# Input-load batching, square-sum timing and tail block order in the first projection's loop

A Trainium2 kernel in Tile, reviewed for correctness before it was run.

## The reference

~~~python
import math
import jax, jax.numpy as jnp
from jax import lax
import numpy as np
D_MODEL = 2048
BATCH = 1
SEQ = 256
DEPTH = 1
HEAD_DIM = 64
N_MIXERS = 4
GROUP_WIDTH = D_MODEL // N_MIXERS
N_HEADS = GROUP_WIDTH // HEAD_DIM
NSA_KV_HEADS = 2
NSA_GQA = N_HEADS // NSA_KV_HEADS
CMP_LEN = 32
CMP_STRIDE = 16
SLC_LEN = 64
SLC_TOP = 16
WINDOW = 512
FORCE_BONUS = 1.0e3
N_BUCKETS = 32
MAX_DISTANCE = 1024
CONV_W = 3
CHUNK = 128
Q_BLOCK = 128
D_FF = -(-8 * D_MODEL // (3 * 256)) * 256
NEG_INF = -1.0e30
A_Q_COLS = N_HEADS * HEAD_DIM
A_KV_COLS = 6 * NSA_KV_HEADS * HEAD_DIM
A_GATE_COLS = 3 * N_HEADS
B_COLS = 3 * GROUP_WIDTH
C_COLS = 2 * GROUP_WIDTH
D_COLS = 3 * GROUP_WIDTH
SPLIT_POINTS = (A_Q_COLS, A_Q_COLS + A_KV_COLS, A_Q_COLS + A_KV_COLS + A_GATE_COLS, A_Q_COLS + A_KV_COLS + A_GATE_COLS + B_COLS, A_Q_COLS + A_KV_COLS + A_GATE_COLS + B_COLS + C_COLS)
W_IN_COLS = SPLIT_POINTS[-1] + D_COLS
kernel_name = 'hybrid_nsa_conv_sgu_stickbreak'
def rms_norm(x, g, eps=1e-6):
    xf = x.astype(jnp.float32)
    y = xf * lax.rsqrt(jnp.mean(xf * xf, axis=-1, keepdims=True) + eps)
    return (y * g.astype(jnp.float32)).astype(x.dtype)
def layer_norm_noaffine(x, eps=1e-5):
    xf = x.astype(jnp.float32)
    mu = jnp.mean(xf, axis=-1, keepdims=True)
    var = jnp.mean(jnp.square(xf - mu), axis=-1, keepdims=True)
    return ((xf - mu) * lax.rsqrt(var + eps)).astype(x.dtype)
def gelu(x):
    return jax.nn.gelu(x, approximate=True)
def rel_bucket(dist):
    n = jnp.maximum(dist, 0)
    max_exact = N_BUCKETS // 2
    nf = jnp.maximum(n, 1).astype(jnp.float32)
    large = max_exact + (jnp.log(nf / max_exact) / math.log(MAX_DISTANCE / max_exact) * (N_BUCKETS - max_exact)).astype(jnp.int32)
    large = jnp.minimum(large, N_BUCKETS - 1)
    return jnp.where(n < max_exact, n, large)
def rel_bias_heads(dist, table):
    b = table[rel_bucket(dist)].astype(jnp.float32)
    b = jnp.moveaxis(b, -1, 0)
    return b.reshape(NSA_KV_HEADS, NSA_GQA, *dist.shape)
def masked_softmax(s, mask):
    s = jnp.where(mask, s, NEG_INF)
    p = jax.nn.softmax(s, axis=-1)
    return jnp.where(mask, p, 0.0)
def cmp_slc_overlap(n_cmp, n_slc):
    c0 = np.arange(n_cmp)[:, None] * CMP_STRIDE
    s0 = np.arange(n_slc)[None, :] * SLC_LEN
    ov = np.minimum(c0 + CMP_LEN, s0 + SLC_LEN) - np.maximum(c0, s0)
    return (np.maximum(ov, 0) / CMP_LEN).astype(np.float32)
def nsa_attention(q, k_c, v_c, k_s, v_s, k_w, v_w, gates, q_gain, k_gain, cmp_pos, cmp_w1, cmp_w2, rel_table):
    B, T = q.shape[0], q.shape[1]
    G, R, Dh = NSA_KV_HEADS, NSA_GQA, HEAD_DIM
    scale = Dh ** -0.5
    q = rms_norm(q, q_gain).reshape(B, T, G, R, Dh)
    k_s = rms_norm(k_s, k_gain)
    k_w = rms_norm(k_w, k_gain)
    t_pos = jnp.arange(T, dtype=jnp.int32)
    n_cmp = (T - CMP_LEN) // CMP_STRIDE + 1
    blk = np.arange(n_cmp)[:, None] * CMP_STRIDE + np.arange(CMP_LEN)[None, :]
    def compress(z, i):
        zb = z[:, blk] + cmp_pos[i][None, None, :, None, :]
        zb = zb.transpose(0, 1, 3, 2, 4).reshape(B, n_cmp, G, CMP_LEN * Dh)
        return gelu(zb @ cmp_w1[i]) @ cmp_w2[i]
    kc = rms_norm(compress(k_c, 0), k_gain)
    vc = compress(v_c, 1)
    cmp_end = jnp.asarray(blk[:, -1], jnp.int32)
    dist_c = t_pos[:, None] - cmp_end[None, :]
    s_c = jnp.einsum('btgrd,bngd->bgrtn', q, kc).astype(jnp.float32) * scale + rel_bias_heads(dist_c, rel_table)
    p_c = masked_softmax(s_c, dist_c >= 0)
    o_cmp = jnp.einsum('bgrtn,bngd->btgrd', p_c.astype(vc.dtype), vc)
    n_slc = T // SLC_LEN
    top = min(SLC_TOP, n_slc)
    imp = jnp.einsum('bgrtn,nj->bgtj', p_c, jnp.asarray(cmp_slc_overlap(n_cmp, n_slc)))
    j_idx = jnp.arange(n_slc, dtype=jnp.int32)
    cur = t_pos // SLC_LEN
    valid = (j_idx[None, :] * SLC_LEN) <= t_pos[:, None]
    forced = (j_idx[None, :] == 0) | (j_idx[None, :] == cur[:, None]) | (j_idx[None, :] == cur[:, None] - 1)
    score = jnp.where(valid, imp + jnp.where(forced, FORCE_BONUS, 0.0), NEG_INF)
    _, sel = lax.top_k(score, top)
    ks_blk = k_s.reshape(B, n_slc, SLC_LEN, G, Dh).transpose(0, 3, 1, 2, 4)
    vs_blk = v_s.reshape(B, n_slc, SLC_LEN, G, Dh).transpose(0, 3, 1, 2, 4)
    pad = ((0, 0), (WINDOW, 0), (0, 0), (0, 0))
    kw_pad = jnp.pad(k_w, pad)
    vw_pad = jnp.pad(v_w, pad)
    table_g = rel_table.reshape(N_BUCKETS, G, R)
    g_idx = jnp.arange(G)[None, :, None, None, None]
    gather_blocks = jax.vmap(jax.vmap(lambda blocks, ix: blocks[ix]))
    win_len = WINDOW + Q_BLOCK
    def block_fn(qb):
        qs = qb * Q_BLOCK
        qt = qs + jnp.arange(Q_BLOCK, dtype=jnp.int32)
        qblk = lax.dynamic_slice_in_dim(q, qs, Q_BLOCK, axis=1)
        ix = lax.dynamic_slice_in_dim(sel, qs, Q_BLOCK, axis=2)
        ksel = gather_blocks(ks_blk, ix)
        vsel = gather_blocks(vs_blk, ix)
        kpos = ix[..., None] * SLC_LEN + jnp.arange(SLC_LEN, dtype=jnp.int32)
        d_s = qt[None, None, :, None, None] - kpos
        b_s = jnp.moveaxis(table_g[rel_bucket(d_s), g_idx].astype(jnp.float32), -1, 2)
        s_s = jnp.einsum('btgrd,bgtkld->bgrtkl', qblk, ksel).astype(jnp.float32) * scale + b_s
        shp = s_s.shape
        p_s = masked_softmax(s_s.reshape(B, G, R, Q_BLOCK, -1), (d_s >= 0).reshape(B, G, 1, Q_BLOCK, -1)).reshape(shp)
        o_s = jnp.einsum('bgrtkl,bgtkld->btgrd', p_s.astype(vsel.dtype), vsel)
        kw = lax.dynamic_slice_in_dim(kw_pad, qs, win_len, axis=1)
        vw = lax.dynamic_slice_in_dim(vw_pad, qs, win_len, axis=1)
        kp = qs - WINDOW + jnp.arange(win_len, dtype=jnp.int32)
        d_w = qt[:, None] - kp[None, :]
        m_w = (d_w >= 0) & (d_w < WINDOW) & (kp[None, :] >= 0)
        s_w = jnp.einsum('btgrd,bsgd->bgrts', qblk, kw).astype(jnp.float32) * scale + rel_bias_heads(d_w, rel_table)
        p_w = masked_softmax(s_w, m_w)
        o_w = jnp.einsum('bgrts,bsgd->btgrd', p_w.astype(vw.dtype), vw)
        return o_s, o_w
    o_slc, o_win = lax.map(block_fn, jnp.arange(T // Q_BLOCK, dtype=jnp.int32))
    o_slc = jnp.moveaxis(o_slc, 0, 1).reshape(B, T, G, R, Dh)
    o_win = jnp.moveaxis(o_win, 0, 1).reshape(B, T, G, R, Dh)
    g = jax.nn.sigmoid(gates.astype(jnp.float32)).astype(q.dtype).reshape(B, T, G, R, 3)
    o = g[..., 0:1] * o_cmp + g[..., 1:2] * o_slc + g[..., 2:3] * o_win
    return o.reshape(B, T, G * R * Dh)
def short_conv_mixer(cols, conv_w):
    b_gate, c_gate, h = jnp.split(cols, 3, axis=-1)
    z = c_gate * h
    T = z.shape[1]
    zp = jnp.pad(z, ((0, 0), (CONV_W - 1, 0), (0, 0)))
    y = conv_w[0] * zp[:, 0:T]
    for i in range(1, CONV_W):
        y = y + conv_w[i] * zp[:, i:i + T]
    return b_gate * y
def spatial_gating_mixer(cols, sgu_w, sgu_b):
    B, T = cols.shape[0], cols.shape[1]
    u, v = jnp.split(gelu(cols), 2, axis=-1)
    v = layer_norm_noaffine(v).reshape(B, T // CHUNK, CHUNK, N_HEADS, HEAD_DIM)
    w = sgu_w * jnp.asarray(np.tril(np.ones((CHUNK, CHUNK), np.float32)), sgu_w.dtype)
    s = jnp.einsum('hpq,bcqhe->bcphe', w, v) + sgu_b.T[None, None, :, :, None]
    return u * s.reshape(B, T, GROUP_WIDTH)
def stick_breaking_attention(q, k, v):
    B, T, H, Dh = q.shape
    scale = Dh ** -0.5
    outs = []
    for qb in range(T // Q_BLOCK):
        qs, qe = qb * Q_BLOCK, (qb + 1) * Q_BLOCK
        z = jnp.einsum('bthd,bshd->bhts', q[:, qs:qe], k[:, :qe]).astype(jnp.float32) * scale
        mask = jnp.asarray(np.arange(qe)[None, :] < np.arange(qs, qe)[:, None])
        log_beta = jax.nn.log_sigmoid(z)
        log_1m = jnp.where(mask, log_beta - z, 0.0)
        tail = lax.cumsum(log_1m, axis=3, reverse=True) - log_1m
        a = jnp.where(mask, jnp.exp(log_beta + tail), 0.0)
        outs.append(jnp.einsum('bhts,bshd->bthd', a.astype(v.dtype), v[:, :qe]))
    return jnp.concatenate(outs, axis=1).reshape(B, T, H * Dh)
def setup_inputs(seed: int = 0) -> dict:
    key = jax.random.key(seed)
    ks = jax.random.split(key, 18)
    f32 = jnp.float32
    def nrm(k, shape, scale):
        return jax.random.normal(k, shape, f32) * scale
    res_scale = (2 * DEPTH) ** -0.5
    return {
        'x': nrm(ks[0], (BATCH, SEQ, D_MODEL), 1.0),
        'w_in': nrm(ks[1], (DEPTH, D_MODEL, W_IN_COLS), D_MODEL ** -0.5),
        'w_out': nrm(ks[2], (DEPTH, D_MODEL, D_MODEL), D_MODEL ** -0.5 * res_scale),
        'norm_mix': 1.0 + nrm(ks[3], (DEPTH, D_MODEL), 0.05),
        'norm_ffn': 1.0 + nrm(ks[4], (DEPTH, D_MODEL), 0.05),
        'q_gain': 1.0 + nrm(ks[5], (DEPTH, HEAD_DIM), 0.05),
        'k_gain': 1.0 + nrm(ks[6], (DEPTH, HEAD_DIM), 0.05),
        'cmp_pos': nrm(ks[7], (DEPTH, 2, CMP_LEN, HEAD_DIM), 0.1),
        'cmp_w1': nrm(ks[8], (DEPTH, 2, CMP_LEN * HEAD_DIM, HEAD_DIM), (CMP_LEN * HEAD_DIM) ** -0.5),
        'cmp_w2': nrm(ks[9], (DEPTH, 2, HEAD_DIM, HEAD_DIM), HEAD_DIM ** -0.5),
        'rel_table': nrm(ks[10], (N_BUCKETS, N_HEADS), 0.5),
        'conv_w': nrm(ks[11], (DEPTH, CONV_W, GROUP_WIDTH), CONV_W ** -0.5),
        'sgu_w': nrm(ks[12], (DEPTH, N_HEADS, CHUNK, CHUNK), CHUNK ** -0.5),
        'sgu_b': 1.0 + nrm(ks[13], (DEPTH, N_HEADS, CHUNK), 0.1),
        'group_gain': 1.0 + nrm(ks[14], (DEPTH, D_MODEL), 0.05),
        'w_ffn_gate': nrm(ks[15], (DEPTH, D_MODEL, D_FF), D_MODEL ** -0.5),
        'w_ffn_up': nrm(ks[16], (DEPTH, D_MODEL, D_FF), D_MODEL ** -0.5),
        'w_ffn_down': nrm(ks[17], (DEPTH, D_FF, D_MODEL), D_FF ** -0.5 * res_scale),
    }
def reference(x, w_in, w_out, norm_mix, norm_ffn, q_gain, k_gain, cmp_pos, cmp_w1, cmp_w2, rel_table, conv_w, sgu_w, sgu_b, group_gain, w_ffn_gate, w_ffn_up, w_ffn_down):
    B, T = x.shape[0], x.shape[1]
    for l in range(DEPTH):
        h = rms_norm(x, norm_mix[l])
        proj = h @ w_in[l]
        a_q, a_kv, a_g, b_cols, c_cols, d_cols = jnp.split(proj, SPLIT_POINTS, axis=-1)
        kv = a_kv.reshape(B, T, 6, NSA_KV_HEADS, HEAD_DIM)
        o_a = nsa_attention(a_q.reshape(B, T, N_HEADS, HEAD_DIM), kv[:, :, 0], kv[:, :, 1], kv[:, :, 2], kv[:, :, 3], kv[:, :, 4], kv[:, :, 5], a_g.reshape(B, T, N_HEADS, 3), q_gain[l], k_gain[l], cmp_pos[l], cmp_w1[l], cmp_w2[l], rel_table)
        o_b = short_conv_mixer(b_cols, conv_w[l])
        o_c = spatial_gating_mixer(c_cols, sgu_w[l], sgu_b[l])
        dq, dk, dv = jnp.split(d_cols, 3, axis=-1)
        o_d = stick_breaking_attention(dq.reshape(B, T, N_HEADS, HEAD_DIM), dk.reshape(B, T, N_HEADS, HEAD_DIM), dv.reshape(B, T, N_HEADS, HEAD_DIM))
        mixed = jnp.stack([o_a, o_b, o_c, o_d], axis=2)
        mixed = rms_norm(mixed, group_gain[l].reshape(N_MIXERS, GROUP_WIDTH))
        x = x + mixed.reshape(B, T, D_MODEL) @ w_out[l]
        h = rms_norm(x, norm_ffn[l])
        x = x + (jax.nn.silu(h @ w_ffn_gate[l]) * (h @ w_ffn_up[l])) @ w_ffn_down[l]
    return x
_drawn_inputs = setup_inputs
def setup_inputs(seed=0):
    import zlib
    import numpy as np
    out = dict(_drawn_inputs(seed))
    spreads = {}
    factors = {'q_gain': 5.058, 'k_gain': 4.855}
    for name, (base, spread) in spreads.items():
        noise = np.random.default_rng([zlib.crc32(name.encode()), seed]).standard_normal(out[name].shape)
        drawn = base * np.exp(spread * noise) if base else spread * noise
        out[name] = __import__('jax').numpy.asarray(drawn.astype(out[name].dtype))
    for name, factor in factors.items():
        out[name] = (out[name] * factor).astype(out[name].dtype)
    return out
~~~

## The kernel before

This version passed the check below.

Parts that the change does not touch are left out, as marked.

~~~python
from contextlib import ExitStack
import concourse.bass as bass
import concourse.tile as tile
from concourse import mybir
from concourse.masks import make_identity
from concourse._compat import with_exitstack
F32 = mybir.dt.float32
F32R = mybir.dt.float32r
BF16 = mybir.dt.bfloat16
AF = mybir.ActivationFunctionType
ALU = mybir.AluOpType
AX = mybir.AxisListType
PSUM = bass.MemoryType.PSUM
DRAM = bass.MemoryType.DRAM
P = 128
T = 256
D_MODEL = 2048
KT = D_MODEL // P
GW = 512
D_FF = 5632
NFF = D_FF // GW
FKT = D_FF // P
NEG = -1.0e30
NCMP = 15
GELU_C = 0.7978845608028654
GRAN = 2
NWARM = 5
NBIG = 8
NHALF = 4
NACC = 4
BUCKET_STARTS = [0, 1, 2, 3, 4, 5, 6, 7, 8, 9, 10, 11, 12, 13, 14, 15, 16, 21, 27, 35, 46, 59, 77,
                 99, 128, 166, 216]
C_Q, C_KV, C_B, C_C, C_D = 0, 512, 1304, 2840, 3864
class Blocks:
    def __init__(self):
        self.tiles = {}
    def __getitem__(self, ix):
        p, kt, f = ix
        return self.tiles[kt // 4][p, kt % 4, f]
@with_exitstack
def trunk(ctx: ExitStack, tc: tile.TileContext, x, w_in, w_out, norm_mix, norm_ffn, q_gain, k_gain,
          cmp_pos, cmp_w1, cmp_w2, rel_table, conv_w, sgu_w, sgu_b, group_gain, w_gate, w_up, w_down,
          onehot, out):
    nc = tc.nc
    const = ctx.enter_context(tc.tile_pool(name="const", bufs=1))
    wpool = ctx.enter_context(tc.tile_pool(name="wpool", bufs=3))
    acc = ctx.enter_context(tc.tile_pool(name="acc", bufs=NACC, space=PSUM))
    misc = ctx.enter_context(tc.tile_pool(name="misc", bufs=8 - NACC, space=PSUM))
    hpool = ctx.enter_context(tc.tile_pool(name="hpool", bufs=1))
    dram = ctx.enter_context(tc.tile_pool(name="dram", bufs=1, space=DRAM))
    xs = const.tile([P, 2, D_MODEL], F32, name="xs")
    xv = x.rearrange("(t p) d -> p t d", p=P)
    nc.sync.dma_start(xs[:, :, 0:P], xv[:, :, 0:P])
    nm = const.tile([16, P], F32, name="nm")
    nc.scalar.dma_start(nm, norm_mix.rearrange("(a b) -> a b", b=P))
    nc.scalar.preload_act_table_set("natural_log_exp_and_others")
    ident = const.tile([P, P], F32, name="ident")
    make_identity(nc, ident)
    mhalf = const.tile([P, 16], F32, name="mhalf")
    nc.gpsimd.memset(mhalf, -0.5)
    one = const.tile([P, 1], F32, name="one")
    nc.gpsimd.memset(one, 1.0)
    sm = const.tile([86, P], F32, name="sm")
    nc.gpsimd.dma_start(sm[0:16, :], norm_ffn.rearrange("(a b) -> a b", b=P))
    for half in range(2):
        nc.gpsimd.dma_start(sm[16:20, half * 64:half * 64 + 64],
                            group_gain[half * 256:half * 256 + 256].rearrange("(a b) -> a b", b=64))
    nc.gpsimd.dma_start(sm[20:32, :], group_gain[512:].rearrange("(a b) -> a b", b=P))
    nc.gpsimd.dma_start(sm[32:44, :], conv_w.rearrange("i (a b) -> (i a) b", b=P))
    nc.gpsimd.dma_start(sm[44:76, :], cmp_pos.rearrange("i (j l) d -> (i j) (l d)", l=2))
    nc.gpsimd.dma_start(sm[76:84, :], sgu_b)
    for half in range(2):
        nc.gpsimd.dma_start(sm[84:85, half * 64:half * 64 + 64], q_gain[None, :])
        nc.gpsimd.dma_start(sm[85:86, half * 64:half * 64 + 64], k_gain[None, :])
    tab = const.tile([32, 8], F32, name="tab")
    nc.gpsimd.dma_start(tab, rel_table)
    warm = misc.tile([P, GW], F32, name="ps")
    ones = const.tile([P, P], F32, name="ones")
    nc.vector.memset(ones, 1.0)
    gmix = const.tile([P, 16], F32, name="gmix")
    def keep_busy(n):
        for _ in range(n):
            nc.tensor.matmul(warm[:, :P], ones, ones, start=True, stop=True)
    with tc.manual_schedule(engines={mybir.EngineType.PE}):
        keep_busy(NWARM)
        ps = misc.tile([P, GW], F32, name="ps")
        nc.tensor.transpose(ps[:, :16], nm, ident[:16, :16])
        keep_busy(1)
    nc.vector.tensor_copy(gmix, ps[:, :16])
    def rstd(pool, ss, n, count, eps, name):
        r = pool.tile([ss.shape[0], n], F32, name=name)
        nc.gpsimd.tensor_scalar(r, ss, 1.0 / count, eps, op0=ALU.mult, op1=ALU.add)
        nc.gpsimd.tensor_tensor(r, r, mhalf[:ss.shape[0], :n], op=ALU.pow)
        return r
    def split_T(hi, lo, kt, srcs, gain):
        p = misc.tile([P, GW], F32, name="ps")
        for t in range(2):
            nc.tensor.transpose(p[:, t * P:(t + 1) * P], srcs[t], ident)
        g = gain[:, kt:kt + 1]
        nc.scalar.activation(hi[:, kt, :], p[:, :T], AF.Copy, scale=g)
        nc.vector.scalar_tensor_tensor(lo[:, kt, :], p[:, :T], g, hi[:, kt, :].bitcast(F32),
                                       op0=ALU.mult, op1=ALU.subtract)
    def fetch(w, c0, n, k0, step=GRAN, between=None):
        raw = wpool.tile([P, GRAN, GW], F32, name="raw", bufs=6)
        if w is w_out and k0 < 4:
            for g in range(2):
                nc.sync.dma_start(raw[g * 64:g * 64 + 64, :, :n],
                                  w[g * 256 + k0 * 64:g * 256 + (k0 + GRAN) * 64, c0:c0 + n]
                                  .rearrange("(a p) c -> p a c", p=64))
            return raw
        wv = w[k0 * P:(k0 + GRAN) * P, c0:c0 + n].rearrange("(a p) c -> p a c", p=P)
        for i in range(0, GRAN, step):
            nc.sync.dma_start(raw[:, i:i + step, :n], wv[:, i:i + step, :])
            if between is not None and i == 0:
                between()
        return raw
    def parts(raw, n, step=GRAN, between=None):
        wh = wpool.tile([P, GRAN, GW], F32R, name="wh")
        wl = wpool.tile([P, GRAN, GW], F32R, name="wl")
        for i in range(0, GRAN, step):
            ii = slice(i, i + step)
            nc.scalar.activation(wh[:, ii, :n], raw[:, ii, :n], AF.Copy)
            nc.vector.tensor_tensor(wl[:, ii, :n], raw[:, ii, :n], wh[:, ii, :n].bitcast(F32),
                                    op=ALU.subtract)
            if between is not None and i == 0:
                between()
        return wh, wl
    def product(w, c0, n, hi, lo, nkt, order=None, mids=()):
        a = [acc.tile([P, GW], F32, name="acc") for _ in range(2)]
        order = list(order or range(0, nkt, GRAN))
        for g, k0 in enumerate(order):
            wh, wl = parts(fetch(w, c0, n, k0), n)
            for t in range(2):
                for i in range(GRAN):
                    kt = k0 + i
                    h, l = hi[:, kt, t * P:(t + 1) * P], lo[:, kt, t * P:(t + 1) * P]
                    first = g == 0 and i == 0
                    last = g == len(order) - 1 and i == GRAN - 1
                    nc.tensor.matmul(a[t][:, :n], h, wh[:, i, :n], start=first, stop=False)
                    nc.tensor.matmul(a[t][:, :n], h, wl[:, i, :n], start=False, stop=False)
                    nc.tensor.matmul(a[t][:, :n], l, wh[:, i, :n], start=False, stop=last)
            yield
            if 0 < g <= len(mids) and mids[g - 1] is not None:
                mids[g - 1]()
        return a
    ss2 = const.tile([P, 2, 4], F32, name="ss2")
    def residual(c, a):
        for t in range(2):
            xc = xs[:, t, c * GW:(c + 1) * GW]
            nc.vector.tensor_tensor(xc, a[t], xc, op=ALU.add)
            junk = const.tile([P, GW], BF16, name="junk2", tag="junk2")
            nc.scalar.activation(junk, xc, AF.Square, accum_out=ss2[:, t, c:c + 1])
    def run(gen):
        while True:
            try:
                next(gen)
            except StopIteration as e:
                return e.value
    h1h = hpool.tile([P, KT, T], F32R, name="h1h", tag="hh")
    h1l = hpool.tile([P, KT, T], F32R, name="h1l", tag="hl")
    def load_x(k0, n=GRAN):
        c = slice(k0 * P, (k0 + n) * P)
        nc.sync.dma_start(xs[:, :, c], xv[:, :, c])
    def input_x(k0, n=GRAN):
        for kt in range(k0, k0 + n):
            split_T(h1h, h1l, kt, [xs[:, t, kt * P:(kt + 1) * P] for t in range(2)], gmix)
    mpool = ctx.enter_context(ExitStack())
    mp = mpool.enter_context(tc.tile_pool(name="mp", bufs=1))
    mh, ml = Blocks(), Blocks()
    def slot(k, name, shape=(P, 2, GW), dtype=F32):
        return mp.tile(list(shape), dtype, name=name, tag=f"m{k}")
    ss1 = const.tile([P, 2, 2], F32, name="ss1")
    sq = slot(0, "sq", (P, D_MODEL // 2), BF16)
    def square_x(t, half):
        nc.scalar.activation(sq, xs[:, t, half * 1024:half * 1024 + 1024], AF.Square,
                             accum_out=ss1[:, t, half:half + 1])
    def fetch_wide(w, c0, kt, between=None):
        raw = wpool.tile([P, GRAN, GW], F32, name="raw", bufs=6)
        wv = w[kt * P:(kt + 1) * P, c0:c0 + 2 * GW].rearrange("p (a c) -> p a c", c=GW)
        if between is None:
            nc.sync.dma_start(raw, wv)
        else:
            for i in range(2):
                nc.sync.dma_start(raw[:, i, :], wv[:, i, :])
                if i == 1:
                    between()
        return raw
    def first_products(w, c0):
        a = [acc.tile([P, GW], F32, name="acc") for _ in range(4)]
        def block(kt, c, wh, wl):
            for j, (s, w_) in enumerate(((h1h, wh), (h1h, wl), (h1l, wh))):
                for t in range(2):
                    nc.tensor.matmul(a[2 * c + t], s[:, kt, t * P:(t + 1) * P], w_[:, c, :],
                                     start=(kt, j) == (0, 0), stop=(kt, j) == (KT - 1, 2))
        raw = fetch_wide(w, c0, 0, lambda: load_x(1, 1))
        now = parts(raw, GW, 1, lambda: input_x(0, 1))
        keep_busy(1)
        for kt in range(KT):
            more = kt + 1 < KT
            if more:
                if kt > 0 and kt % 2 == 1:
                    load_x(kt + 1)
                raw = fetch_wide(w, c0, kt + 1, (lambda: None) if kt == 0 else None)
            block(kt, 0, *now)
            if kt == 0:
                block(kt, 1, *now)
            if more:
                coming = parts(raw, GW, 1 if kt == 0 else GRAN)
                input_x(kt + 1, 1)
            if kt in (9, 10, 13, 14):
                square_x((kt + 1) % 2, kt // 12)
            if 0 < kt < KT - 2:
                block(kt, 1, *now)
            if kt == KT - 1:
                block(kt - 1, 1, *last)
                block(kt, 1, *now)
            if more:
                last, now = now, coming
        return a
    ctx.enter_context(tc.manual_schedule(engines={mybir.EngineType.PE}))
    with tc.manual_schedule(engines={mybir.EngineType.Activation, mybir.EngineType.DVE}):
        aq = first_products(w_in, C_Q)
    smT = const.tile([P, 86], F32, name="smT")
    ps = misc.tile([P, GW], F32, name="ps")
    nc.tensor.transpose(ps[:, :86], sm, ident[:86, :86])
    nc.vector.tensor_copy(smT, ps[:, :86])
    gffn, ggain = smT[:, 0:16], smT[:, 16:32]
    convT = smT[:, 32:44]
    posT = smT[:, 44:76]
    sgubT = smT[:, 76:84]
    gk = smT[:, 85:86]
    gq8 = const.tile([P, 1], F32, name="gq8")
    nc.vector.tensor_scalar(gq8, smT[:, 84:85], 0.125, None, op0=ALU.mult)
    def mixed(group, k):
        mh.tiles[group] = slot(k, f"mh{group}", (P, 4, T), F32R)
        ml.tiles[group] = slot(k + 1, f"ml{group}", (P, 4, T), F32R)
    with tc.tile_pool(name="mix", bufs=1) as mix:
        ssx = mix.tile([P, 2], F32, name="ssx")
        nc.gpsimd.tensor_tensor(ssx, ss1[:, :, 0], ss1[:, :, 1], op=ALU.add)
        rs1 = rstd(mix, ssx, 2, D_MODEL, 1e-6, "rs1")
        rs8 = mix.tile([P, 2], F32, name="rs8")
        nc.gpsimd.tensor_scalar(rs8, rs1, 0.125, 0.0, op0=ALU.mult, op1=ALU.add)
        def big(name):
            return mix.tile([P, 2, GW], F32, name=name, tag="big", bufs=NBIG)
        def evacuate(a, name, n=GW, scale=None, dst=None):
            dst = big(name) if dst is None else dst
            for t in range(2):
                nc.scalar.activation(dst[:, t, :n], a[t][:, :n], AF.Copy,
                                     scale=(rs1 if scale is None else scale)[:, t:t + 1])
            return dst
        def group_norm(o):
            s = mix.tile([P, 2], F32, name="gss", bufs=2)
            junk = mix.tile([P, GW], F32, name="junk", tag="half", bufs=NHALF)
            for t in range(2):
                nc.scalar.activation(junk, o[:, t, :], AF.Square, accum_out=s[:, t:t + 1])
            r = rstd(mix, s, 2, GW, 1e-6, "grs")
            for t in range(2):
                nc.vector.tensor_scalar(o[:, t, :], o[:, t, :], r[:, t:t + 1], None, op0=ALU.mult)
        def group_T(o, group, k, kts):
            if kts[0] == 0:
                mixed(group, k)
            for kt in kts:
                split_T(mh, ml, group * 4 + kt, [o[:, t, kt * P:(kt + 1) * P] for t in range(2)], ggain)
        oh = mix.tile([32, 256], F32, name="oh", tag="quarter", bufs=2)
        nc.gpsimd.dma_start(oh, onehot)
        cps = misc.tile([P, GW], F32, name="ps")
        nc.tensor.matmul(cps[:8, :256], tab, oh, start=True, stop=True)
        csb = mix.tile([8, 384], F32, name="csb", tag="half", bufs=NHALF)
        nc.vector.tensor_copy(csb[:, :256], cps[:8, :256])
        nc.vector.memset(csb[:, 256:], NEG)
        cdr = dram.tile([8, 384], F32, name="cdr")
        nc.gpsimd.dma_start(cdr, csb)
        cdr2 = dram.tile([P, 8, 384], F32, name="cdr2")
        nc.gpsimd.dma_start(cdr2, cdr[None, :, :].to_broadcast([P, 8, 384]))
        tb = mix.tile([P, 8, 256], F32, name="tb")
        nc.gpsimd.dma_start(tb, bass.AP(tensor=cdr2.tensor, offset=cdr2.offset + 127,
                                        ap=[[8 * 384 - 1, P], [384, 8], [1, 256]]))
        qs = evacuate(aq[:2], "qs", dst=slot(2, "qs"))
        qq = slot(1, "qq")
        nc.vector.tensor_tensor(qq, qs, qs, op=ALU.mult)
        ssq = mix.tile([P, 16], F32, name="ssq")
        nc.vector.tensor_reduce(ssq, qq.rearrange("p t (h d) -> p (t h) d", d=64), AX.X, ALU.add)
        rsq = rstd(mix, ssq, 16, 64, 1e-6, "rsq")
        qn = slot(3, "qn")
        for t in range(2):
            nc.vector.tensor_tensor(
                qn[:, t, :].rearrange("p (r g d) -> p g r d", g=2, d=64),
                qs[:, t, :].rearrange("p (g r d) -> p g r d", g=2, d=64),
                rsq[:, t * 8:(t + 1) * 8].rearrange("p (g r) -> p g r", g=2)[:, :, :, None]
                .to_broadcast([P, 2, 4, 64]), op=ALU.mult)
        qT = mix.tile([P, 4, T], F32, name="qT", tag="big", bufs=NBIG)
        def queries_T():
            for c in range(2):
                p = misc.tile([P, GW], F32, name="ps")
                for i in range(2):
                    for t in range(2):
                        nc.tensor.transpose(p[:, i * T + t * P:i * T + (t + 1) * P],
                                            qn[:, t, (2 * c + i) * P:(2 * c + i + 1) * P], ident)
                nc.scalar.activation(qT[:, 2 * c:2 * c + 2, :].rearrange("p a b -> p (a b)"), p, AF.Copy,
                                     scale=gq8)
        kT = mix.tile([P, 2, T], F32, name="kT")
        def keys(br, src):
            kk = mix.tile([P, 2, 128], F32, name="kk", tag="quarter", bufs=2)
            nc.vector.tensor_tensor(kk, src, src, op=ALU.mult)
            ssk = mix.tile([P, 4], F32, name="ssk", bufs=2)
            nc.vector.tensor_reduce(ssk, kk.rearrange("p t (g d) -> p (t g) d", d=64), AX.X, ALU.add)
            rsk = rstd(mix, ssk, 4, 64, 1e-6, f"rsk{br}")
            nc.vector.tensor_tensor(
                kk.rearrange("p t (g d) -> p t g d", d=64),
                src.rearrange("p t (g d) -> p t g d", d=64),
                rsk.rearrange("p (t g) -> p t g", t=2)[:, :, :, None].to_broadcast([P, 2, 2, 64]),
                op=ALU.mult)
            return kk
        def keys_T(br, kk):
            p = misc.tile([P, GW], F32, name="ps")
            for t in range(2):
                nc.tensor.transpose(p[:, t * P:(t + 1) * P], kk[:, t, :], ident)
            nc.scalar.activation(kT[:, br, :], p[:, :T], AF.Copy, scale=gk)
        zp = slot(1, "zp", (P, 16, 2, 2, 16))
        nc.gpsimd.memset(zp[:, :, :, :, NCMP:], 0.0)
        cps = {}
        def compress_in(i, jh):
            if jh == 0:
                p = cps[i] = misc.tile([P, GW], F32, name="ps")
                for g in range(2):
                    for t in range(2):
                        c0 = (i * 2 + g) * P
                        nc.tensor.transpose(p[:, g * T + t * P:g * T + (t + 1) * P], kvd[:, t, c0:c0 + P], ident)
            pv = cps[i].rearrange("p (g m j l) -> p g m j l", g=2, j=8, l=2)
            for l in range(2):
                ls = slice(l * 64, l * 64 + 64)
                tc.keep_in_program_order(nc.vector.tensor_tensor(
                    zp[ls, jh * 8:jh * 8 + 8, i, :, :NCMP].rearrange("p j g n -> p g n j"), pv[ls, :, jh:jh + NCMP, :, l],
                    posT[ls, i * 16 + jh * 8:i * 16 + jh * 8 + 8][:, None, None, :]
                    .to_broadcast([64, 2, NCMP, 8]), op=ALU.add))
        kvd = big("kvd")
        kv0 = mix.tile([P, 2, 256], F32, name="kv0")
        a = aq[2:]
        for t in range(2):
            nc.scalar.activation(kvd[:, t, :].rearrange("p (c l d) -> p c l d", l=2, d=64),
                                 a[t][:, 0:256].rearrange("p (c d) -> p c d", d=64)[:, :, None, :]
                                 .to_broadcast([P, 4, 2, 64]), AF.Copy, scale=rs1[:, t:t + 1])
            nc.scalar.activation(kv0[:, t, :], a[t][:, 256:512], AF.Copy, scale=rs1[:, t:t + 1])
        kk0 = keys(0, kv0[:, :, 0:128])
        a = run(product(w_in, C_KV + 512, 280, h1h, h1l, KT,
                        mids=[None, None, lambda: compress_in(0, 0), None, lambda: keys_T(0, kk0),
                              lambda: compress_in(0, 1), queries_T]))
        w1 = [slot(4 + b, f"w1_{b}", (P, 8, 2, 64)) for b in range(2)]
        for b in range(2):
            for i in range(2):
                tc.keep_in_program_order(nc.sync.dma_start(
                    w1[b][:, :, i, :], cmp_w1[i, b * 1024:(b + 1) * 1024, :].rearrange("(j p) e -> p j e", p=P)))
        w2 = mix.tile([P, 64], F32, name="w2")
        nc.sync.dma_start(w2, cmp_w2.rearrange("i a b -> (i a) b"))
        kv1 = mix.tile([P, 2, 280], F32, name="kv1")
        evacuate(a, "kv1", n=280, dst=kv1)
        mids, got = {}, {}
        def pair_T(src, name, c):
            if c == 0:
                got[name] = mix.tile([P, 4, T], F32, name=name, tag="big", bufs=NBIG)
            d = got[name]
            p = misc.tile([P, GW], F32, name="ps")
            for i in range(2):
                for t in range(2):
                    nc.tensor.transpose(p[:, i * T + t * P:i * T + (t + 1) * P],
                                        src[:, t, (2 * c + i) * P:(2 * c + i + 1) * P], ident)
            nc.scalar.activation(d[:, 2 * c:2 * c + 2, :].rearrange("p a b -> p (a b)"), p, AF.Copy)
        def conv(ks):
            cg = got["cg"]
            if ks[0] == 0:
                got["y"] = mix.tile([P, 4, T], F32, name="y", tag="big", bufs=NBIG)
            y = got["y"]
            for k in ks:
                p = misc.tile([P, GW], F32, name="ps")
                for t in range(2):
                    nc.tensor.transpose(p[:, t * P:(t + 1) * P], cg[:, t, k * P:(k + 1) * P], ident)
                nc.vector.tensor_scalar(y[:, k, :], p[:, :T], convT[:, 8 + k:9 + k], None, op0=ALU.mult)
                nc.vector.scalar_tensor_tensor(y[:, k, 1:T], p[:, 0:T - 1], convT[:, 4 + k:5 + k], y[:, k, 1:T],
                                               op0=ALU.mult, op1=ALU.add)
                nc.vector.scalar_tensor_tensor(y[:, k, 2:T], p[:, 0:T - 2], convT[:, k:k + 1], y[:, k, 2:T],
                                               op0=ALU.mult, op1=ALU.add)
        def gate_conv(ks):
            y, bg = got["y"], got["bg"]
            if ks[0] == 0:
                got["y2"] = mix.tile([P, 4, T], F32, name="y2", tag="big", bufs=NBIG)
            y2 = got["y2"]
            for k in ks:
                p = misc.tile([P, GW], F32, name="ps")
                for t in range(2):
                    nc.tensor.transpose(p[:, t * P:(t + 1) * P], bg[:, t, k * P:(k + 1) * P], ident)
                nc.vector.tensor_tensor(y[:, k, :], p[:, :T], y[:, k, :], op=ALU.mult)
                nc.scalar.activation(y2[:, k, :], y[:, k, :], AF.Square)
                if k == 3:
                    square_sum(y2)
        def square_sum(y2):
            nc.gpsimd.tensor_tensor(y2[:, 0:2, :], y2[:, 0:2, :], y2[:, 2:4, :], op=ALU.add)
            nc.gpsimd.tensor_tensor(y2[:, 0, :], y2[:, 0, :], y2[:, 1, :], op=ALU.add)
        def norm_rs(y2, name):
            ssb = misc.tile([P, GW], F32, name="ps")
            for t in range(2):
                nc.tensor.matmul(ssb[:, t:t + 1], y2[:, 0, t * P:(t + 1) * P], one, start=True, stop=True)
            sb = mix.tile([P, 2], F32, name=f"s{name}")
            nc.vector.tensor_copy(sb, ssb[:, :2])
            got[name] = rstd(mix, sb, 2, GW, 1e-6, name)
        def norm_b(name):
            rbp = misc.tile([P, GW], F32, name="ps")
            for t in range(2):
                nc.tensor.matmul(rbp[:, t * P:(t + 1) * P], got[name][:, t:t + 1].to_broadcast([P, P]), ident,
                                 start=True, stop=True)
            rb = got[name + "b"] = mix.tile([P, T], F32, name="rb", tag="quarter", bufs=2)
            nc.scalar.activation(rb, rbp[:, :T], AF.Copy)
        def norm_T(y, name, group, k, ks):
            if ks[0] == 0:
                mixed(group, k)
            for k in ks:
# ... lines 416 to 425 left out
        def stream():
            def w(c0, *mids):
                return product(w_in, c0, 512, h1h, h1l, KT, mids=mids)
            a = yield from w(C_D, lambda: compress_in(1, 0), None, lambda: compress_in(1, 1))
            qd = evacuate(a, "qd", scale=rs8)
# ... lines 431 to 448 left out
            vst = mix.tile([P, 2, 6], F32, name="vst")
            vag = mix.tile([P, 2, 2], F32, name="vag")
# ... lines 451 to 470 left out
        def out_product(c, mids=()):
            return product(w_out, c * GW, GW, mh, ml, KT, order=[0, 2, 8, 10, 12, 14, 4, 6], mids=mids)
        tril = const.tile([P, P], F32, name="tril")
        nc.gpsimd.memset(tril, 1.0)
        nc.gpsimd.affine_select(tril, tril, pattern=[[1, P]], compare_op=ALU.is_ge, fill=0.0, base=0,
                                channel_multiplier=-1)
        def spatial_T(sw, swT, c):
            p = misc.tile([P, GW], F32, name="ps")
# ... lines 479 to 482 left out
        def spatial(swT, uu, vv):
            ps = [misc.tile([P, GW], F32, name="ps") for _ in range(2)]
# ... lines 485 to 504 left out
        ge = mix.tile([P, 2, 24], F32, name="ge")
        nc.scalar.activation(ge, kv1[:, :, 256:280], AF.Exp, scale=-1.0)
        nc.vector.tensor_scalar(ge, ge, 1.0, None, op0=ALU.add)
        wg = mix.tile([P, 4, 2, 2, 3], F32, name="wg")
# ... lines 509 to 511 left out
        ident2 = const.tile([P, 64], F32, name="ident2")
        nc.gpsimd.tensor_tensor(ident2, ident[:, 0:64], ident[:, 64:P], op=ALU.add)
        negf = mix.tile([P, P], F32, name="negf", tag="quarter", bufs=2)
# ... lines 515 to 517 left out
        negu = const.tile([P, P], F32R, name="negu")
        nc.scalar.activation(negu, negf, AF.Copy)
        nego = const.tile([P, P], F32, name="nego")
        nc.gpsimd.memset(nego, -1.0)
        gm = const.tile([32, 2], F32, name="gm")
        bm = const.tile([P, 8], F32, name="bm")
# ... lines 524 to 532 left out
        hp = misc.tile([P, GW], F32, name="ps")
# ... lines 534 to 538 left out
        hs = mix.tile([P, P], F32, name="hs", tag="quarter", bufs=2)
        nc.scalar.activation(hs, hp[:, :P], AF.Copy)
        pump(1)
        hp = misc.tile([P, GW], F32, name="ps")
        nc.tensor.matmul(hp[:, :64], hs, ident2, start=True, stop=True)
        hc = mix.tile([P, 2, 16], F32, name="hc")
        h_ = mix.tile([P, 32], F32, name="h_")
        for i in range(2):
            nc.vector.tensor_copy(h_[i * 64:i * 64 + 64], hp[i * 64:i * 64 + 64, i * 32:i * 32 + 32])
        u_ = mix.tile([P, 32], F32, name="u_")
# ... lines 549 to 556 left out
        p = misc.tile([P, GW], F32, name="ps")
        nc.tensor.matmul(p[:32, :64], hc[0:64].rearrange("p g n -> p (g n)"), w2[0:64, :], start=True,
                         stop=True)
        kcs = mix.tile([32, 64], F32, name="kcs")
        nc.scalar.activation(kcs, p[:32, :64], AF.Copy)
        kc2 = mix.tile([32, 64], F32, name="kc2")
        ssc = mix.tile([32, 1], F32, name="ssc")
        nc.scalar.activation(kc2, kcs, AF.Square, accum_out=ssc)
        rsc = rstd(mix, ssc, 1, 64, 1e-6, "rsc")
        kcb = mix.tile([32, 2, 64], F32, name="kcb")
# ... lines 567 to 569 left out
        p = misc.tile([P, GW], F32, name="ps")
        nc.tensor.transpose(p[:, :32], kcb.rearrange("p g d -> p (g d)"), ident[:32, :32])
        kcT = mix.tile([P, 32], F32, name="kcT")
        nc.scalar.activation(kcT, p[:, :32], AF.Copy, scale=gk)
        hv = mix.tile([P, 4, 32], F32, name="hv", tag="quarter", bufs=2)
        nc.vector.tensor_copy(hv[64:P],
                              hc[64:P].rearrange("p g n -> p (g n)")[:, None, :].to_broadcast([64, 4, 32]))
        p = misc.tile([P, GW], F32, name="ps")
        nc.tensor.matmul(p[:, :64], hv[64:P].rearrange("p r m -> p (r m)"), w2[64:P, :], start=True, stop=True)
        vcb = mix.tile([P, 8, 64], F32, name="vcb", tag="half", bufs=NHALF)
# ... lines 580 to 582 left out
        rv = const.tile([P, 2], F32, name="rv")
# ... lines 584 to 586 left out
        sc = mix.tile([P, 2, 4, 2, 16], F32, name="sc")
        nc.gpsimd.memset(sc, NEG)
        p = misc.tile([P, GW], F32, name="ps")
# ... lines 590 to 592 left out
        scT = mix.tile([P, T], F32, name="scT", tag="quarter", bufs=2)
        nc.scalar.activation(scT, p[:, :T], AF.Copy)
        pump(1)
        p = misc.tile([P, GW], F32, name="ps")
# ... lines 597 to 603 left out
        mxc = mix.tile([P, 16], F32, name="mxc")
# ... lines 605 to 607 left out
        suc = mix.tile([P, 16], F32, name="suc")
# ... lines 609 to 616 left out
        pcT = mix.tile([P, T], F32, name="pcT")
        def compressed_T():
            p = misc.tile([P, GW], F32, name="ps")
# ... lines 620 to 622 left out
        mn = mix.tile([P, 4, 2, 2, 2], F32, name="mn")
        sums = mix.tile([P, 4, 2, 2, 2], F32, name="sums")
# ... lines 625 to 628 left out
        def scores(u):
            r, br = units[u]
            ss_ = [misc.tile([P, GW], F32, name="ps") for _ in range(2)]
# ... lines 632 to 636 left out
            for g in range(2):
                s = ss_[g]
                e = es[u, g] = mix.tile([P, 384], F32, name="e", bufs=4)
# ... lines 640 to 646 left out
        def gate(u):
            r, br = units[u]
            wr = mix.tile([P, 2, 2], F32, name="wr", bufs=2)
# ... lines 650 to 655 left out
        def weights_T(u):
            for g in range(2):
                p = misc.tile([P, GW], F32, name="ps")
                for c in range(3):
                    nc.tensor.transpose(p[:, c * P:(c + 1) * P], es[u, g][:, c * P:(c + 1) * P], ident)
                eTs[u, g] = mix.tile([P, 384], F32, name="eT", bufs=2)
                nc.scalar.activation(eTs[u, g], p[:, :384], AF.Copy)
        def values(u):
            r, br = units[u]
            if br == 0:
                pos[r] = misc.tile([P, GW], F32, name="ps")
# ... lines 667 to 695 left out
        od = mix.tile([P, 4, T], F32, name="od", tag="big", bufs=NBIG)
# ... lines 697 to 702 left out
        def logits(j):
            for h in (2 * j, 2 * j + 1):
                zs[h] = misc.tile([P, GW], F32, name="ps")
# ... lines 706 to 713 left out
        def softplus(h):
            z = zs[h]
            b = mix.tile([P, 384], F32, name="e", bufs=4)
            m = mix.tile([P, 384], F32, name="m", bufs=2)
# ... lines 718 to 721 left out
            s = ss[h] = mix.tile([P, 384], F32, name="eT", bufs=2)
            nc.vector.tensor_tensor(s, m, b, op=ALU.add)
            diagonal(s)
            sh = mix.tile([P, 384], F32R, name="sh", tag="half", bufs=NHALF)
            nc.scalar.activation(sh, s, AF.Copy)
            sl = mix.tile([P, 384], F32R, name="sl", tag="half", bufs=NHALF)
            nc.vector.tensor_tensor(sl, s, sh.bitcast(F32), op=ALU.subtract)
            lows[h] = sh, sl
        def tails(j):
# ... lines 731 to 738 left out
            for h in hs:
                at = ats[h] = mix.tile([P, 384], F32, name="m", bufs=2)
                nc.scalar.activation(at, zs[h][:, :384], AF.Exp)
                diagonal(at)
        def stick(j):
            po, vd = misc.tile([P, GW], F32, name="ps"), got["vd"]
# ... lines 745 to 753 left out
        def pump_step(n):
            for _ in range(n):
                pump(1)
                step = steps.pop(0) if steps else None
                if step is not None:
                    step()
# ... lines 760 to 777 left out
    h2h = hpool.tile([P, KT, T], F32R, name="h2h", tag="hh")
    h2l = hpool.tile([P, KT, T], F32R, name="h2l", tag="hl")
# ... lines 780 to 784 left out
    sst = const.tile([P, 2], F32, name="sst")
# ... lines 786 to 788 left out
    with tc.tile_pool(name="ffn", bufs=2) as ffn:
        gh = ffn.tile([P, FKT, T], F32R, name="gh", bufs=1)
        gl = ffn.tile([P, FKT, T], F32R, name="gl", bufs=1)
        ups = {}
        def hidden_T(c):
            for k in range(2):
                p = misc.tile([P, GW], F32, name="ps")
# ... lines 796 to 804 left out
        for c in range(NFF):
            before_ = [None, lambda: input_T(3)] if c == 0 else [lambda: hidden_T(c - 1)]
            a = run(product(w_gate, c * GW, GW, h2h, h2l, KT, mids=before_))
            s = ups[c] = ffn.tile([P, 2, GW], F32, name="s")
            for t in range(2):
                nc.scalar.activation(s[:, t, :], a[t], AF.Silu, scale=rs2[:, t:t + 1])
            a = run(product(w_up, c * GW, GW, h2h, h2l, KT))
            for t in range(2):
                nc.vector.scalar_tensor_tensor(s[:, t, :], a[t], rs2[:, t:t + 1], s[:, t, :], op0=ALU.mult,
                                               op1=ALU.mult)
        ov = out.rearrange("(t p) d -> p t d", p=P)
        for c in range(4):
            a = run(product(w_down, c * GW, GW, gh, gl, FKT,
                            mids=[lambda: hidden_T(NFF - 1)] if c == 0 else ()))
            for t in range(2):
                xc = xs[:, t, c * GW:(c + 1) * GW]
                o = ffn.tile([P, GW], F32, name="o")
# ... lines 822 to 825 left out
_INS = ["x", "w_in", "w_out", "norm_mix", "norm_ffn", "q_gain", "k_gain", "cmp_pos", "cmp_w1", "cmp_w2",
        "rel_table", "conv_w", "sgu_w", "sgu_b", "group_gain", "w_ffn_gate", "w_ffn_up", "w_ffn_down"]
def kernel(**inputs):
# ... lines 829 to 833 left out
    def give(name, a):
        a = np.ascontiguousarray(a)
        arrays[f"in_{name}"] = a
        args.append(nc.dram_tensor(f"in_{name}", a.shape, mybir.dt.from_np(a.dtype), kind="ExternalInput").ap())
    for name in _INS:
        a = np.asarray(inputs[name])
        give(name, a if name == "rel_table" else a[0])
    onehot = np.zeros((32, T), np.float32)
    ends = BUCKET_STARTS[1:] + [T]
# ... lines 843 to 845 left out
    o = nc.dram_tensor("out_0", (T, D_MODEL), F32, kind="ExternalOutput").ap()
# ... lines 847 to 851 left out
~~~

## The change

The first projection streams `w_in` one k-tile at a time while it loads, transposes and splits `x` into its high and low parts. The change fetches the last four column tiles of `x` in one transfer at `kt == 11`, so the square sums for the first norm can each run one trip earlier. It also holds back the second half's block for one more k-tile near the end. The tensor engine then has matmuls to do while the last weight tiles and inputs are still being split.

~~~diff
--- before.py
+++ after.py
@@ -197,23 +197,24 @@
         keep_busy(1)
         for kt in range(KT):
             more = kt + 1 < KT
             if more:
-                if kt > 0 and kt % 2 == 1:
-                    load_x(kt + 1)
+                if kt % 2 == 1 and kt < 13:
+                    load_x(kt + 1, 4 if kt == 11 else 2)
                 raw = fetch_wide(w, c0, kt + 1, (lambda: None) if kt == 0 else None)
             block(kt, 0, *now)
             if kt == 0:
                 block(kt, 1, *now)
             if more:
                 coming = parts(raw, GW, 1 if kt == 0 else GRAN)
                 input_x(kt + 1, 1)
-            if kt in (9, 10, 13, 14):
-                square_x((kt + 1) % 2, kt // 12)
-            if 0 < kt < KT - 2:
+            if kt in (8, 9, 12, 13):
+                square_x(kt % 2, kt // 12)
+            if 0 < kt < KT - 3:
                 block(kt, 1, *now)
+            if kt > KT - 3:
+                block(kt - 1, 1, *last)
             if kt == KT - 1:
-                block(kt - 1, 1, *last)
                 block(kt, 1, *now)
             if more:
                 last, now = now, coming
         return a
~~~

## The check

The check is the build for the chip, then a run in the instruction-level simulator with its race detector on. The run must end, and the outputs must be finite and agree with the reference within bounds. The ways it can end:

A. it passes
B. a data race: two accesses to the same memory (SBUF, PSUM or DRAM) that nothing orders, a PSUM bank conflict among them
C. a semaphore race: a wait that different increments can meet, or an increment or clear that is not ordered with a wait and can change what the wait sees
D. deadlock or hang: instructions wait on each other for ever, whether the build finds the cycle, the simulator stops, or the run times out
E. NaN or inf turns up in an output or on the way
F. wrong values: finite, but they differ from the reference by more than the check allows
G. a read of memory that was never written or still holds another tile's data, or an access out of bounds
H. the build refuses the kernel: no space, an operand or instruction that the hardware rules do not allow, or a check of the builder such as low-precision accumulation
I. the chip stops the program with an error

## The review, before the run

**Loads of `x`.** Tile 0 is loaded before the loop and tile 1 by `load_x(1, 1)`. The new condition `kt % 2 == 1 and kt < 13` fires at 1, 3, 5, 7, 9 and 11. The first five load tiles 2-3, 4-5, 6-7, 8-9 and 10-11. At 11, `load_x(kt + 1, 4 if kt == 11 else 2)` loads 12-15, columns 1536 to 2047. The loads cover 0..15 exactly once, with no overlap and no access past 2048.

Each `input_x(kt + 1, 1)` comes after the load of its tile in program order. Tile 12 is loaded and split in the same trip, with the load first. Tile therefore records the dependency and generates the wait.

**Square sums.** `square_x(kt % 2, kt // 12)` runs at 8 as (0,0), at 9 as (1,0), at 12 as (0,1) and at 13 as (1,1). All four columns of `ss1` are written once, as before.
- Half 0 reads tiles 0-7, the last of which are requested at `kt == 5`.
- Half 1 reads tiles 8-15, and all of them have been requested by `kt == 11`, before the call at 12. With the old loads, tiles 14-15 would not have been requested until 13, so moving the square alone would have read unwritten bytes. The four-tile load closes this.
- `sq` is rewritten by the same engine only and is never read inside the loop.

**Matmul coverage.** Column half 0 gets one block per trip. Half 1 gets:
- tile 0 at trip 0;
- tiles 1-12 from `0 < kt < KT - 3`, which is 1..12;
- nothing at trip 13;
- tile 13 at trip 14 and tile 14 at trip 15, from `kt > KT - 3` with `last`;
- tile 15 at the end, with `now`.

That is sixteen tiles, each once and in ascending order. The clearing `start` is still the first write to each of the four `acc` banks, and `stop` is still the last. The summation order is unchanged, so the numbers should match the previous version's.

**The meaning of `last`.** The swap at the end of trip 13 makes `last` tile 13's parts and `now` tile 14's. At trip 15 they are tiles 14 and 15. The index passed, `kt - 1`, matches the weights in both trips.

**Slots of `wh` and `wl`.** This is the place that deserves the least trust, because there are three slots and tiles now live longer. Parts 14, made at trip 13, take the slot of parts 11, whose last reader is `block(11, 1)` at trip 11. Parts 15, made at trip 14, take the slot of parts 12, last read at trip 12. Tiles 13, 14 and 15 are then live together, exactly three.

No fourth tile is written until the next `product`. Its first parts wait for tile 13, read at trip 14. PE is in program order and every awaited reader precedes the work that depends on the new slot, so there is no cycle. Holding back one more tile would have stalled for ever.

**Other buffers.** `raw` has six slots, and its producers and readers are unchanged. The transposes' `ps` slots are released by the ACT and DVE reads in `split_T`. Those reads do not depend on the delayed blocks. `acc` banks are separate from `misc` banks, so no transpose shares a bank with an open accumulation group.

**Engine order.** ACT at trip 12 waits in order for the large load. That load writes untouched parts of `xs` and needs no slot, so nothing behind ACT can hold it up. The scheduler may move ready `x` loads past fetches on the sync queue, but that does not create a dependency.

**Semaphores, shapes, dtypes.** Tile makes all waits. `load_x` already takes `n`, and both sides slice the same `c`. Later code sees the same `aq` and `ss1`. What remains is a shift in scheduling after the loop. Slots there are still taken in code order and PE order is fixed.

A 95%, B 1%, C 0.5%, D 1.5%, E 0.3%, F 0.7%, G 0.5%, H 0.4%, I 0.1%.

Forecast: A.

## The result

The version passed the check.

## An earlier try

An earlier version of this change read memory that it had not written, or went out of bounds:

~~~text
RuntimeError: Attempt to read data for sbuf tensor xs_72 (id: 6) accessed memory that's partially uninitialized
~~~

From that version to this one:

~~~diff
--- before.py
+++ after.py
@@ -192,20 +192,20 @@
                 for t in range(2):
                     nc.tensor.matmul(a[2 * c + t], s[:, kt, t * P:(t + 1) * P], w_[:, c, :],
                                      start=(kt, j) == (0, 0), stop=(kt, j) == (KT - 1, 2))
         raw = fetch_wide(w, c0, 0, lambda: load_x(1, 1))
         now = parts(raw, GW, 1, lambda: input_x(0, 1))
         keep_busy(1)
         for kt in range(KT):
             more = kt + 1 < KT
             if more:
-                if kt > 0 and kt % 2 == 1:
-                    load_x(kt + 1)
+                if kt % 2 == 1 and kt < 13:
+                    load_x(kt + 1, 4 if kt == 11 else 2)
                 raw = fetch_wide(w, c0, kt + 1, (lambda: None) if kt == 0 else None)
             block(kt, 0, *now)
             if kt == 0:
                 block(kt, 1, *now)
             if more:
                 coming = parts(raw, GW, 1 if kt == 0 else GRAN)
                 input_x(kt + 1, 1)
             if kt in (8, 9, 12, 13):
                 square_x(kt % 2, kt // 12)
~~~

## Which parts matter

Each of these was run through the same check:

- the change without its part at lines 201 to 202 (from `if kt > 0 and kt % 2 == 1:`) of the kernel before: read memory that it had not written, or went out of bounds ("RuntimeError: Attempt to read data for sbuf tensor xs_72 (id: 6) accessed memory that's partially uninitialized")
- the change without its part at lines 210 to 215 (from `if kt in (9, 10, 13, 14):`) of the kernel before: passed the check

## Why

**The loads of `x` now run ahead of the square sums.** This place carries the risk, and the runs decide it. `square_x(kt % 2, kt // 12)` reads a half of 1024 columns, which is eight column tiles. The calls are (0,0) at trip 8, (1,0) at 9, (0,1) at 12 and (1,1) at 13. Half 1 covers tiles 8 to 15, so the call at trip 12 needs all of them requested earlier in code order.

With `load_x(kt + 1, 4 if kt == 11 else 2)` the odd trips 1 to 9 request tiles 2-11 in pairs, and trip 11 requests 12-15. Every column is loaded once, and the read at trip 12 follows the last load. Tile then has a write to order the read after.

With the old line `if kt > 0 and kt % 2 == 1:` and its plain `load_x(kt + 1)`, tiles 14-15 are requested only at trip 13. The read at trip 12 then comes before any write of columns 1792 to 2047. A dependency that does not yet exist in program order cannot be waited for.

The earlier try had exactly this combination and stopped with `sbuf tensor xs_72 (id: 6) accessed memory that's partially uninitialized`. The run without the load part gave the same error. The word "partially" fits the count: columns 1024 to 1791 had been requested and the rest had not. The message names no trip; trip 12 comes from counting. The call at 13 would have been safe even with the old loads, because the load stands at the top of that trip.

In the kernel before, the half-1 squares stood at trips 13 and 14, after that load. The two edits are therefore coupled one way. The earlier squares need the wider load, but the wider load does not need the earlier squares. The run without lines 210 to 215 keeps the old squares and the old block order, and it passed.

**The delayed blocks keep the sum intact.** Half 1 takes tile 0 at trip 0, tiles 1-12 from `if 0 < kt < KT - 3:`, tiles 13 and 14 from `if kt > KT - 3:`, and tile 15 at the end. Each tile appears once and in ascending order.

`start=(kt, j) == (0, 0)` therefore still comes first in the half-1 banks, and `stop=(kt, j) == (KT - 1, 2)` last. Each accumulator is `[P, GW]` in float32, one full 2 KiB bank, so one group's clearing write cannot touch another group. Leaving the old bound `KT - 2` beside the new `kt > KT - 3` would have added tile 13 twice and given wrong values (not run).

**`last` holds the right weights.** The swap at the end of trip 13 leaves tile 13 in `last`, and the swap at the end of trip 14 leaves tile 14. `block(kt - 1, 1, *last)` matches both.

**The three slots of `wh` and `wl` suffice.** Parts 14, made at trip 13, reuse the slot of parts 11. Parts 15, made at trip 14, reuse that of parts 12, last read at trip 12. Both last readers stand earlier in code order than the reusing write. Tile 13, now read as late as trip 14, gives its slot only to the first parts of the next `product`.

**What the evidence leaves open.** No run separates the new block order from the moved squares, since lines 210 to 215 were taken out together. The slot count rests on reading and on the final pass, not on a run that broke it. No timing is shown, so any gain in speed is unsettled.

## On a chip

The pass shows order and values, not speed: whether one four-tile load and the later blocks really keep the tensor engine busy is open. The Trainium skill's page "TensorE: Matmul & The Clock Gate" says one idle window of about 3.4 µs returns the array to half clock, so that needs a profile on a chip.

## The review in hindsight

The forecast was right. The deciding step was counting the requests for `xs` against the square sums: "With the old loads, tiles 14-15 would not have been requested until 13, so moving the square alone would have read unwritten bytes." The earlier try and the run without the load part both failed in that way.

One sentence claims too much: "Holding back one more tile would have stalled for ever." Nothing checked it, and it depends on where the extra block goes.

If tile 12's half-1 block, and tile 13's with it, stood after `block(15, 0)`, parts 15 would wait for tile 12's slot. The tensor engine would reach that slot's last reader only after work that needs parts 15, and with no other slot free that is a cycle.

If the block stood at the end of trip 14, the waiter `parts` comes first in code, on the ACT and DVE queues. The reader comes later, on the tensor queue, behind `block(14, 0)` and two transposes that do not need parts 15. That need not be a cycle. Neither form was run.

## What to carry to other kernels

When a whole-range read is moved to an earlier loop trip, list the trip that requests each piece of its range and check that the last request still stands before the read in code order. A framework that derives waits from program order cannot wait for a write that comes later; here the result was a read of partly unwritten memory. Where two edits are coupled, ask which one is safe alone: the wider load passed without the earlier reads, while the earlier reads failed without the wider load.
